# A change to a kernel

A Trainium2 kernel in Tile for eight cores. Each change is traced through the code before it is run; then its result is given, and at the end why.

## The inputs

From the reference program:

~~~python
D_MODEL = 1024
BATCH = 1
SEQ = 1024
DEPTH = 2
N_META = 16
HEAD_DIM = 64
A_Q_HEADS = D_MODEL // HEAD_DIM
A_KV_HEADS = A_Q_HEADS // 4
IDX_HEADS = 8
IDX_DIM = 64
B_HEADS = D_MODEL // HEAD_DIM
D_FF = 4 * D_MODEL
BLOCK = 128
TOPK_MAX = 256
ROPE_THETA = 10000.0
EPS = 1e-6
N_A = DEPTH // 2
N_B = DEPTH - N_A
A_Q_W = A_Q_HEADS * HEAD_DIM
A_KV_W = A_KV_HEADS * HEAD_DIM
IDX_Q_W = IDX_HEADS * IDX_DIM
A_SPLITS = (A_Q_W, A_Q_W + A_KV_W, A_Q_W + 2 * A_KV_W,
            A_Q_W + 2 * A_KV_W + IDX_Q_W, A_Q_W + 2 * A_KV_W + IDX_Q_W + IDX_DIM)
A_IN_W = A_SPLITS[-1] + IDX_HEADS
B_W = B_HEADS * HEAD_DIM
KV_IN_W = 2 * B_W + B_HEADS
kernel_name = "yoco_dsa_fox_hybrid"
_drawn_inputs = setup_float32
def setup_float32(seed: int = 0) -> dict:
    key = jax.random.key(0)
    ks = jax.random.split(key, 18)
    def dense(k, shape, fan_in, scale=1.0):
        return jax.random.normal(k, shape, jnp.float32) * (scale * fan_in ** -0.5)
    def gain(k, shape):
        return 1.0 + 0.02 * jax.random.normal(k, shape, jnp.float32)
    kv_kv = dense(ks[11], (D_MODEL, 2 * B_W), D_MODEL)
    kv_f = dense(ks[17], (D_MODEL, B_HEADS), D_MODEL, 0.25)
    return {
        "x": jax.random.normal(ks[0], (BATCH, SEQ, D_MODEL), jnp.float32),
        "meta_tokens": jax.random.normal(ks[1], (N_META, D_MODEL), jnp.float32),
        "attn_norm": gain(ks[2], (DEPTH, D_MODEL)),
        "mlp_norm": gain(ks[3], (DEPTH, D_MODEL)),
        "mlp_w1": dense(ks[4], (DEPTH, D_MODEL, D_FF), D_MODEL),
        "mlp_w2": dense(ks[5], (DEPTH, D_FF, D_MODEL), D_FF),
        "a_w_in": dense(ks[6], (N_A, D_MODEL, A_IN_W), D_MODEL),
        "a_q_gain": gain(ks[7], (N_A, HEAD_DIM)),
        "a_k_gain": gain(ks[8], (N_A, HEAD_DIM)),
        "a_w_out": dense(ks[9], (N_A, A_Q_W, D_MODEL), A_Q_W),
        "kv_norm": gain(ks[10], (D_MODEL,)),
        "kv_w": jnp.concatenate([kv_kv, kv_f], axis=1),
        "kv_f_bias": jax.random.uniform(ks[12], (B_HEADS,), jnp.float32, 1.0, 4.0),
        "kv_k_gain": gain(ks[13], (HEAD_DIM,)),
        "b_w_q": dense(ks[14], (N_B, D_MODEL, B_W), D_MODEL),
        "b_q_gain": gain(ks[15], (N_B, HEAD_DIM)),
        "b_w_out": dense(ks[16], (N_B, B_W, D_MODEL), B_W),
    }
def setup_float32(seed=0):
    import zlib
    import numpy as np
    out = dict(_drawn_inputs(seed))
    spreads = {}
    factors = {'attn_norm': 3.578,
     'a_q_gain': 8.0,
     'a_k_gain': 8.0,
     'kv_norm': 8.0,
     'kv_k_gain': 8.0,
     'b_q_gain': 8.0}
    for name, (base, spread) in spreads.items():
        noise = np.random.default_rng([zlib.crc32(name.encode()), seed]).standard_normal(out[name].shape)
        drawn = base * np.exp(spread * noise) if base else spread * noise
        out[name] = __import__('jax').numpy.asarray(drawn.astype(out[name].dtype))
    for name, factor in factors.items():
        out[name] = (out[name] * factor).astype(out[name].dtype)
    return out
def setup_inputs():
    return {k: jnp.asarray(v).astype(jnp.bfloat16) for k, v in setup_float32(0).items()}
~~~

## The kernel

This version passes the check below. Parts that the changes do not touch are left out, as marked.

~~~python
from contextlib import ExitStack
import numpy as np
from concourse import mybir
import concourse.bass as bass
F16 = mybir.dt.float16
BF = mybir.dt.bfloat16
F32 = mybir.dt.float32
ALU = mybir.AluOpType
ACT = mybir.ActivationFunctionType
AX = mybir.AxisListType
G8 = [list(range(8))]
DBG = None
EPS = 1e-6
NEG = -1e9
NIT = 8
def input_shard_spec():
    return {}
def _tables():
# ... lines 19 to 42 left out
    blk = np.kron(np.eye(2), np.ones((64, 64))).astype(np.float32) / 64.0
    maskT = np.where(p[:, None] > p[None, :], NEG, 0.0).astype(np.float32)
    mats = np.stack([perm, blk, maskT, maskT.T], axis=1)
    return cs, rw, np.ascontiguousarray(mats)
def kernel(tc, ins, outs):
    nc = tc.nc
    V, S, PL, PE = nc.vector, nc.scalar, nc.gpsimd, nc.tensor
# ... lines 50 to 53 left out
    eye_d = nc.inline_tensor(np.eye(128, dtype=np.float32))
# ... lines 55 to 60 left out
    with ExitStack() as ctx:
# ... lines 62 to 67 left out
        def wload(dst, src, after=None):
            i = nc.sync.dma_start(out=dst, in_=src)
            if len(wchain) >= 2:
                dep(i, wchain[-2], "pace")
            if after is not None:
                dep(i, after, "gate")
            wchain.append(i)
            return i
# ... lines 76 to 82 left out
        eye = eyet[:]
        nc.scalar.dma_start(out=eye, in_=eye_d[:, :])
# ... lines 85 to 91 left out
        wrows = win[0].rearrange("(c p) n -> p c n", p=128)
        nc.sync.dma_start(out=wkiwi[:], in_=wrows[:, :, 2048:2120])
# ... lines 94 to 98 left out
        for hh in range(2):
            nc.sync.dma_start(out=wIv[:, :, 256 * hh : 256 * hh + 256], in_=wrows[:, :, 1536 + 256 * hh : 1792 + 256 * hh])
        rwt = pp.tile([128, 6], F32, name="rwt")
        nc.gpsimd.dma_start(out=rwt[:], in_=rw_d[bass.ds(pid, 1), :, :])
# ... lines 103 to 108 left out
        wKVv = wKV[:].rearrange("p (c n) -> p c n", c=8)
        nc.sync.dma_start(out=wKVv[:, :, 0:256], in_=wrows[:, :, 1024:1280])
        wQ = [wtile(), wtile()]
# ... lines 112 to 114 left out
        def load_w1(l, b, pool="a", after=None):
            t = wtile(pool)
            v = t[:].rearrange("p (c n) -> p c n", c=8)
            wload(v, ins["mlp_w1"][l].rearrange("(c p) n -> p c n", p=128)[:, :, 512 * b : 512 * b + 512], after)
            return v
        def load_w2(l, b, pool="a", after=None):
            t = wtile(pool)
            v = t[:].rearrange("p (f n) -> p f n", f=4)
            wload(v, ins["mlp_w2"][l].rearrange("(f p) n -> p f n", p=128)[:, 4 * b : 4 * b + 4, :], after)
            return v
        def pin(i):
            return tc.keep_in_program_order(i)
# ... lines 127 to 131 left out
        V.tensor_copy(eyeb[:], eye)
# ... lines 133 to 139 left out
        V.memset(epst[:], EPS)
# ... lines 141 to 143 left out
        eyeeps = pp.tile([128, 128], F32, name="eyeeps")
# ... lines 145 to 149 left out
        iot = pp.tile([128, 1040], F32, name="iot")
        def rsqrt_act(dst, src, n, scale=1.0, bias=None):
            S.activation(dst, src, ACT.Ln, scale=scale, bias=epst[:n, :] if bias is None else bias)
            S.activation(dst, dst, ACT.Exp, scale=-0.5)
        with tc.sbuf_pool(name="L0", bufs=1) as p0:
            oT = p0.tile([128, 8, 130], F16, name="oT")
            kT = p0.tile([128, 4, 1040], F16, name="kT")
            vaug = p0.tile([128, 9, 4, 128], F16, name="vaug")
            qhi = p0.tile([128, 16, 130], F16, name="qhi")
            q2 = p0.tile([68, 16, 130], F16, name="q2")
            B = p0.tile([128, 1040], BF, name="B")
            vmall = p0.tile([16, 256], F16, name="vmall")
            k2 = p0.tile([68, 4, 1040], F16, name="k2")
            with tc.sbuf_pool(name="L0i", bufs=1) as pi, tc.psum_pool(name="psA", bufs=4) as ps:
                kiall = pi.tile([128, 8, 260], F16, name="kiall")
                kall = pi.tile([128, 8, 520], F16, name="kall")
                vall = pi.tile([128, 8, 256], F16, name="vall")
                with tc.collective(replica_groups=G8, shared_outs=[kiall[:], kall[:], vall[:], vmall[:]], sems=4) as cc:
                    wps = ps.tile([128, 512], F32, name="wps", tag="sm")
# ... lines 169 to 172 left out
                    jk = pi.tile([128, 1040], BF, name="jk", tag="jk", bufs=2)
                    S.activation(jk[:, 0:1024], xn[:], ACT.Square, accum_out=s2[:, 0:1])
                    jk2 = pi.tile([128, 1040], BF, name="jk2", tag="jk", bufs=2)
                    V.scalar_tensor_tensor(jk2[0:2, 0:1024], xm[:], 1.0, xm[:], ALU.mult, ALU.mult, accum_out=s2[0:2, 1:2])
                    gps = ps.tile([128, 16], BF, name="gps", tag="sm")
                    PE.transpose(gps[:], growA[:], eyeb[0:16, 0:16])
                    V.tensor_copy(gA[:], gps[:])
                    xps = ps.tile([128, 8, 128], BF, name="xps", tag="sm")
                    for c in range(8):
                        PE.transpose(xps[:, c, :], xn[:, c * 128 : (c + 1) * 128], eyeb[:])
                    xmps = ps.tile([128, 8, 2], BF, name="xmps", tag="sm")
# ... lines 184 to 187 left out
                    S.copy(xT[:, 4:8, 0:128], xps[:, 4:8, :])
                    vr = pi.tile([128, 2, 2], F32, name="vr")
                    nt = pi.tile([128, 2], F32, name="nt")
                    dgv = pi.tile([128, 2, 130], F32, name="dgv")
                    PL.memset(dgv[:, :, 128:130], 0.0)
                    def rstat(w_):
                        a = slice(w_, w_ + 1)
                        V.tensor_scalar(vr[:, 0, a], s2[:, a], 1.0 / 1024.0, EPS, ALU.mult, ALU.add)
                        S.activation(vr[:, 1, a], vr[:, 0, a], ACT.Ln)
                        S.activation(vr[:, 1, a], vr[:, 1, a], ACT.Exp, scale=-0.5)
                        V.tensor_tensor(nt[:, a], vr[:, 1, a], vr[:, 1, a], ALU.mult)
                        V.tensor_tensor(nt[:, a], nt[:, a], vr[:, 0, a], ALU.mult)
                        V.tensor_scalar(nt[:, a], nt[:, a], -0.5, 1.5, ALU.mult, ALU.add)
                        V.tensor_tensor(vr[:, 1, a], vr[:, 1, a], nt[:, a], ALU.mult)
                    rstat(0)
                    xhl = pi.tile([128, 2, 8, 130], BF, name="xhl")
                    for c in range(8):
                        S.activation(xhl[:, 0, c, :], xT[:, c, :], ACT.Copy, scale=gA[:, c : c + 1])
                        V.scalar_tensor_tensor(xhl[:, 1, c, :], xT[:, c, :], gA[:, c : c + 1], xhl[:, 0, c, :], ALU.mult, ALU.subtract)
                        if c == 1:
                            rstat(1)
# ... lines 209 to 214 stand in the diff
                            for hl in range(2):
                                i_ = PE.matmul(dst, lhsT=w[:, c, col0 : col0 + ncol], rhs=xhl[:, hl, c, 0:n], start=c == 0 and hl == 0, stop=c == 7 and hl == 1)
                                if pin_ and first is None:
                                    pin(i_)
                                first = first or i_
                        return first
                    kips = ps.tile([64, 130], F32, name="kips", tag="sm")
                    proj(kips[:], wkiwi, 0, 64, 130)
                    vps = ps.tile([128, 2, 130], F32, name="vps", tag="sm")
                    PE.matmul(vps[:], lhsT=onesf[:], rhs=dgv[:], start=True, stop=True)
                    bc = pi.tile([128, 2, 130], F32, name="bc")
                    V.tensor_copy(bc[:], vps[:])
                    vbc, rbc = bc[:, 0, :], bc[:, 1, :]
                    ki32 = pi.tile([64, 130], F32, name="ki32")
                    V.tensor_tensor(ki32[:], kips[:], rbc[0:64, :], ALU.mult)
                    kirot = ps.tile([64, 130], F32, name="kirot", tag="sm")
                    PE.matmul(kirot[:], lhsT=perm[0:64, 0:64], rhs=ki32[:], start=True, stop=True)
                    kia = pi.tile([64, 130], F32, name="kia")
# ... lines 233 to 235 left out
                    V.tensor_tensor(kia[:], kia[:], kib[:], ALU.add)
                    kicat = pi.tile([128, 2, 130], F16, name="kicat")
                    V.tensor_copy(kicat[0:64, 0, :], kia[:])
                    S.copy(kicat[64:128, 0, :], kia[:])
                    V.tensor_tensor(kicat[0:64, 1, :], kia[:], kicat[0:64, 0, :], ALU.subtract)
                    V.tensor_copy(kicat[64:128, 1, :], kicat[0:64, 1, :])
                    inc = cc.remote_dma_broadcast_einops(kiall[:], kicat[:].rearrange("p a f -> p (a f)"), remote_sem=cc.sems[0], repeat="R p f -> S p R f")
                    cc.wait_inc(cc.sems[0], inc, acquire=[kiall[:]])
                    wips = ps.tile([128, 8], F32, name="wips", tag="sm")
# ... lines 245 to 250 left out
                    S.activation(sg[:], wips[:], ACT.Sign)
                    wis = pi.tile([128, 8], F32, name="wis")
                    S.copy(wis[:], wips[:])
# ... lines 254 to 256 left out
                    for p_ in range(2):
                        qp = ps.tile([128, 2, 128], F32, name="qips", tag="lp")
# ... lines 259 to 261 left out
                        S.copy(t_[:], qp[:])
                        qi32.append(t_)
                    for p_ in range(2):
                        qirot = ps.tile([128, 2, 128], F32, name="qirot", tag="lp")
# ... lines 266 to 270 left out
                        V.tensor_tensor(qia[:], qia[:], qib[:], ALU.add)
                        js = slice(2 * p_, 2 * p_ + 2)
                        S.copy(qih[:, js, :], qia[:])
                        V.tensor_tensor(qil[:, js, :], qia[:], qih[:, js, :], ALU.subtract)
                    class Grp:
                        pass
                    def q_proj(n_, chunks, w, E=None):
                        G = Grp()
                        m_ = len(chunks)
                        G.m, G.a = m_, chunks[0]
                        G.p = ps.tile([128, 3, 130], F32, name="qps", tag="sm")
                        for jj, j in enumerate(chunks):
                            proj(G.p[:, jj, :], w[j // 4], 128 * (j % 4), 128, 130, n_ == "q")
                        G.raw = pi.tile([128, 3, 130], F32, name="raw", tag="raw", bufs=3)
                        G.sqt = pi.tile([128, 3, 130], F32, name="sqt", tag="sqt", bufs=3)
                        return G
                    def q_evac(G, g, tag):
                        m_ = G.m
                        pin(S.activation(G.sqt[:, 0:m_, :], G.p[:, 0:m_, :], ACT.Square))
                        pin(S.activation(G.raw[:, 0:m_, :], G.p[:, 0:m_, :], ACT.Copy, scale=g))
                        G.st = ps.tile([128, 3, 130], F32, name="nst", tag=tag)
                        PE.matmul(G.st[:, 0:m_, :], lhsT=blk, rhs=G.sqt[:, 0:m_, :], start=True, stop=False)
                        PE.matmul(G.st[:, 0:m_, :], lhsT=eyeeps[:], rhs=vbc.unsqueeze(1).to_broadcast([128, m_, 130]), start=False, stop=True)
                    def q_norm(G, tag):
                        m_ = G.m
                        scl = G.sqt
                        pin(S.activation(scl[:, 0:m_, :], G.st[:, 0:m_, :], ACT.Ln))
                        pin(S.activation(scl[:, 0:m_, :], scl[:, 0:m_, :], ACT.Exp, scale=-0.5))
                        pin(PL.tensor_tensor(G.raw[:, 0:m_, :], G.raw[:, 0:m_, :], scl[:, 0:m_, :], ALU.mult))
                        G.rt = ps.tile([128, 3, 130], F32, name="nrt", tag=tag)
                        PE.matmul(G.rt[:, 0:m_, :], lhsT=perm, rhs=G.raw[:, 0:m_, :], start=True, stop=True)
                    def q_rope(G):
                        m_ = G.m
                        raw, scl = G.raw[:, 0:m_, :], G.sqt[:, 0:m_, :]
                        pin(S.copy(scl, G.rt[:, 0:m_, :]))
                        pin(PL.tensor_tensor(raw, raw, cst[:, 0:1, :].to_broadcast([128, m_, 130]), ALU.mult))
                        pin(PL.tensor_tensor(scl, scl, cst[:, 1:2, :].to_broadcast([128, m_, 130]), ALU.mult))
                        pin(PL.tensor_tensor(raw, raw, scl, ALU.add))
                    gps2 = ps.tile([128, 28], BF, name="gps2", tag="sm")
                    PE.transpose(gps2[:], grow[:], eyeb[0:28, 0:28])
# ... lines 311 to 319 stand in the diff
                    q_norm(gk, "sm")
                    q_rope(gk)
                    kcat = pi.tile([128, 4, 130], F16, name="kcat")
                    kr = gk.raw[:, 0:2, :]
                    k16 = pi.tile([128, 2, 130], F16, name="k16")
                    pin(PL.tensor_copy(k16[:], kr))
                    for e in range(2):
                        pin(PL.tensor_copy(kcat[0:64, e::2, :], k16[64 * e : 64 * e + 64, :, :]))
# ... lines 328 to 341 stand in the diff
                    lpm = [ps.tile([128, 4, 16], F32, name="lpm%d" % e, tag="lp") for e in range(2)]
# ... lines 343 to 360 stand in the diff
                                pin(S.activation(rl[:], lp[e][:], ACT.Relu, scale=aw[:, h : h + 1]))
                                if h == 0:
# ... lines 363 to 371 stand in the diff
                    wO = [wtile(), wtile()]
                    for b in range(2):
# ... lines 374 to 486 stand in the diff
                pin(S.activation(neyeb[:], eye, ACT.Copy, scale=-1.0))
                pin(S.copy(blkb[:], blk))
                pin(S.copy(fb[:], fbb[:]))
            wp2 = ctx.enter_context(tc.sbuf_pool(name="wpool2", bufs=5, side="right"))
            wpools["b"] = wp2
            w2 += [load_w2(0, b, "b") for b in range(0, 5)]
            with tc.sbuf_pool(name="L0a", bufs=2) as pa, tc.psum_pool(name="psB", bufs=2) as ps:
                eye4 = pa.tile([128, 4, 128], BF, name="eye4", bufs=1)
                V.tensor_copy(eye4[:], eyeb[:].unsqueeze(1).to_broadcast([128, 4, 128]))
                junk = pa.tile([128, 1024], BF, name="junk", bufs=1)
                def max_pass(g):
                    m4 = pa.tile([128, 4], F32, name="m4")
                    msp = ps.tile([128, 4, 16], F32, name="msp", tag="st", bufs=6)
                    for hh in range(4):
                        PE.matmul(msp[:, hh, :], lhsT=qhi[:, 4 * g + hh, 0:128], rhs=kT[:, g, 0:16], start=True, stop=True)
                    mt = pa.tile([128, 4, 16], F32, name="mt")
                    V.tensor_tensor(mt[:], msp[:], B[:, 0:16].unsqueeze(1).to_broadcast([128, 4, 16]), ALU.add)
                    mt2 = pa.tile([128, 4], F32, name="mt2")
                    V.tensor_reduce(mt2[:], mt[:], AX.X, ALU.max)
                    for hh in range(4):
                        for a in range(2):
                            sp = ps.tile([128, 512], F32, name="sp", tag="st", bufs=6)
                            PE.matmul(sp[:], lhsT=qhi[:, 4 * g + hh, 0:128], rhs=kT[:, g, 16 + 512 * a : 528 + 512 * a], start=True, stop=True)
                            prev = mt2 if a == 0 else m4
                            V.tensor_tensor_reduce(out=junk[:, 0:512], in0=sp[:], in1=B[:, 16 + 512 * a : 528 + 512 * a], scale=1.0, scalar=prev[:, hh : hh + 1], op0=ALU.add, op1=ALU.max, accum_out=m4[:, hh : hh + 1])
# ... lines 512 to 518 left out
                    V.tensor_tensor(q2[64:68, 4 * g : 4 * g + 4, 0:128], mtp[:].unsqueeze(1).to_broadcast([4, 4, 128]), eyet[0:4, 0:4].unsqueeze(2).to_broadcast([4, 4, 128]), ALU.mult)
                def attend(g):
                    pv = ps.tile([128, 4, 128], F32, name="pv", tag="pv", bufs=2)
                    for ch in range(9):
# ... lines 523 to 528 left out
                        PE.matmul(sv, lhsT=kT[:, g, c0 : c0 + nk], rhs=qhi[:, 4 * g : 4 * g + 4, q0:128], start=True, stop=False)
                        PE.matmul(sv, lhsT=B[:, c0 : c0 + nk], rhs=eye4[:, :, q0:128], start=False, stop=False)
                        PE.matmul(sv, lhsT=k2[:, g, c0 : c0 + nk], rhs=q2[:, 4 * g : 4 * g + 4, q0:128], start=False, stop=True)
                        pt = pa.tile([128, 4, 128], BF, name="pt", bufs=4)
                        S.activation(pt[0:nk, :, q0:128], sv, ACT.Exp)
                        PE.matmul(pv[:, :, q0:128], lhsT=vaug[0:nk, ch, g, :], rhs=pt[0:nk, :, q0:128], start=ch == 0, stop=ch == 8)
# ... lines 535 to 537 left out
                    S.activation(rl4[:], rl4[:], ACT.Exp, scale=-1.0)
                    for e in range(2):
                        V.tensor_tensor(oT[64 * e : 64 * e + 64, 2 * g : 2 * g + 2, 0:128], pv[0:64, e::2, :], rl4[:, e::2, :], ALU.mult)
                def meta_queries():
                    mm = pa.tile([8, 16], F32, name="mm")
                    V.tensor_scalar(mm[:], iot[0:8, 0:16], rwt[0:8, 3:4], NEG, ALU.is_gt, ALU.mult)
                    qmh = pa.tile([128, 32], F16, name="qmh")
                    V.tensor_copy(qmh[:].rearrange("p (h t) -> p h t", t=2), qhi[:, :, 128:130])
                    qml = pa.tile([64, 32], F16, name="qml")
                    V.tensor_copy(qml[:].rearrange("p (h t) -> p h t", t=2), q2[0:64, :, 128:130])
                    psm = ps.tile([8, 4, 16], F32, name="psm", tag="st", bufs=6)
                    for g in range(4):
                        PE.matmul(psm[:, g, :], lhsT=qmh[:, 8 * g : 8 * g + 8], rhs=kT[:, g, 0:16], start=True, stop=False)
                        PE.matmul(psm[:, g, :], lhsT=qml[:, 8 * g : 8 * g + 8], rhs=kT[0:64, g, 0:16], start=False, stop=True)
                    sm = pa.tile([8, 4, 16], F32, name="sm")
                    V.tensor_tensor(sm[:], psm[:], mm[:].unsqueeze(1).to_broadcast([8, 4, 16]), ALU.add)
                    mxm = pa.tile([8, 4], F32, name="mxm")
                    V.tensor_reduce(mxm[:], sm[:], AX.X, ALU.max)
                    V.tensor_tensor(sm[:], sm[:], mxm[:].unsqueeze(2).to_broadcast([8, 4, 16]), ALU.subtract)
                    S.activation(sm[:], sm[:], ACT.Exp)
                    V.tensor_reduce(mxm[:], sm[:], AX.X, ALU.add)
                    V.reciprocal(mxm[:], mxm[:])
                    pmn = pa.tile([8, 4, 16], F16, name="pmn")
                    V.tensor_tensor(pmn[:], sm[:], mxm[:].unsqueeze(2).to_broadcast([8, 4, 16]), ALU.mult)
# ... lines 562 to 567 left out
                    for g in range(4):
                        PE.matmul(pvm[:, g, :, :], lhsT=vmall[:, 64 * g : 64 * g + 64], rhs=pmts[:, g, :], start=True, stop=True)
# ... lines 570 to 577 left out
                if DBG:
                    DBG(tc, "oT", oT[:]); DBG(tc, "kT", kT[:]); DBG(tc, "qhi", qhi[:]); DBG(tc, "B", B[:])
                for a in range(0, 8, 2):
# ... lines 581 to 584 left out
                    V.tensor_tensor(hT[:, a : a + 2, :], op[:], xT[:, a : a + 2, :], ALU.add)
# ... lines 586 to 613 left out
        def load_cols(src):
            r_ = []
            for b in range(2):
                t = wtile()
                tv = t[:].rearrange("p (c n) -> p c n", c=8)
                wload(tv, src[:, :, 512 * b : 512 * b + 512])
                r_.append(tv)
# ... lines 621 to 625 left out
        for b in range(2):
            wload(wO1[b][:].rearrange("p (c n) -> p c n", c=4), ins["b_w_out"][0].rearrange("(c p) n -> p c n", p=128)[:, 4 * b : 4 * b + 4, :])
        with tc.sbuf_pool(name="M0", bufs=1) as pm, tc.psum_pool(name="psC", bufs=4) as ps:
            zT = mlp_up(pm, ps, 0, 130, w1)
            for a in range(0, 8, 2):
# ... lines 631 to 634 left out
                V.tensor_tensor(hT[:, a : a + 2, :], yp[:], hT[:, a : a + 2, :], ALU.add)
        if DBG:
            DBG(tc, "hT1", hT[:])
        with tc.sbuf_pool(name="L1", bufs=1) as p1:
            kall = p1.tile([128, 8, 130], F16, name="kall1")
            qall = p1.tile([128, 8, 128], F16, name="qall1")
            vall = p1.tile([128, 8, 130], F16, name="vall1")
# ... lines 642 to 646 left out
            PL.memset(va1[:], 1.0)
# ... lines 648 to 651 left out
            PL.memset(sel48[:], 0.0)
            for hl in range(2):
                V.tensor_scalar(sel48[32 * hl : 32 * hl + 16, :], rwt[0:16, 4:6], 16.0, None, ALU.mult)
            PL.memset(one16[:], 1.0)
            cbt = p1.tile([128, 2, 1040], F32, name="cbt")
            nck = p1.tile([128, 9, 2], F32, name="nck")
            with tc.collective(replica_groups=G8, shared_outs=[kall[:], qall[:], vall[:], lall[:], oall[:]], sems=5) as cc:
                with tc.sbuf_pool(name="L1a", bufs=1) as pa, tc.psum_pool(name="psD", bufs=3) as ps:
# ... lines 660 to 667 left out
                    def projT(dst, w, j, src, n):
                        for c in range(8):
                            PE.matmul(dst, lhsT=w[j // 4][:, c, 128 * (j % 4) : 128 * (j % 4) + 128], rhs=src[:, c, 0:n], start=c == 0, stop=c == 7)
                    def qkproj(w, src, n, g, send):
                        for grp in ((0, 1, 2), (3, 4, 5), (6, 7)):
                            m_ = len(grp)
                            kp = ps.tile([128, 3, 130], F32, name="kp1", tag="mm")
                            for jj, j in enumerate(grp):
                                projT(kp[:, jj, 0:n], w, j, src, n)
# ... lines 677 to 696 left out
                    inc = cc.remote_dma_broadcast_einops(lall[:], ab[:], remote_sem=cc.sems[3], repeat="R p f -> S p R f")
                    cc.wait_inc(cc.sems[3], inc, acquire=[lall[:]])
                    inc = cc.remote_dma_broadcast_einops(kall[:], ksend[:], remote_sem=cc.sems[0], rearrange="R p S f -> S p R f")
                    cc.wait_inc(cc.sems[0], inc, acquire=[kall[:]])
                    qsend = pa.tile([128, 8, 128], F16, name="qsend")
                    qkproj(wQ1, uq, 128, g8q[:], qsend)
                    inc = cc.remote_dma_broadcast_einops(qall[:], qsend[:], remote_sem=cc.sems[1], rearrange="R p S f -> S p R f")
                    cc.wait_inc(cc.sems[1], inc, acquire=[qall[:]])
                    vsend = pa.tile([128, 8, 130], F16, name="vsend")
                    for grp in ((0, 1, 2), (3, 4, 5), (6, 7)):
                        m_ = len(grp)
# ... lines 708 to 711 left out
                    inc = cc.remote_dma_broadcast_einops(vall[:], vsend[:], remote_sem=cc.sems[2], rearrange="R p S f -> S p R f")
                    cc.wait_inc(cc.sems[2], inc, acquire=[vall[:]])
                    def order(dst, src, meta=True):
                        if meta:
                            i_ = V.tensor_copy(dst[:, 16:1040].rearrange("p (k R i) -> p k R i", k=8, R=8), src[:, :, 0:128].rearrange("p R (k i) -> p k R i", k=8))
# ... lines 717 to 757 left out
                with tc.sbuf_pool(name="L1b", bufs=2) as pa, tc.psum_pool(name="psE", bufs=2) as ps:
# ... lines 759 to 825 left out
                    inc = cc.remote_dma_broadcast_einops(oall[:], osend[:], remote_sem=cc.sems[4], rearrange="R p S f -> S p R f")
                    cc.wait_inc(cc.sems[4], inc, acquire=[oall[:]])
# ... lines 828 to 838 left out
        with tc.sbuf_pool(name="M1", bufs=1) as pm, tc.psum_pool(name="psG", bufs=3) as ps:
# ... lines 840 to 842 left out
            with tc.collective(replica_groups=G8, shared_outs=[yall[:]], sems=len(pieces)) as cc:
# ... lines 844 to 851 left out
                for pi_, (a, b) in enumerate(pieces):
# ... lines 853 to 857 left out
                    inc = cc.remote_dma_broadcast_einops(yv[pi_], ys[:, 0 : b - a], remote_sem=cc.sems[pi_], repeat="R p f -> S p R f")
                    cc.wait_inc(cc.sems[pi_], inc, acquire=[yv[pi_]])
                    for k in range(8):
                        (nc.sync if k % 2 else nc.scalar).dma_start(out=ov[k, :, :, a:b], in_=yv[pi_][16 * k : 16 * k + 16])
~~~

## The check

Each version is built for the chip and then run in the instruction-level simulator with its race detector on. The run must end, and the outputs must be finite and agree with the reference within bounds. A version can fail by a data race, a semaphore race, a deadlock, NaN or inf, wrong values, a read of memory that it has not written, or a refusal by the build. The simulator fills memory that was never written with NaN and refuses most reads of bytes that still belong to an earlier tile. Tile gives a tile its slot at its first write; tiles of one tag take their slots in the order in which the code first writes them, while other ready work may be reordered; a deadlock over slots is found when the kernel is built.

## Change 1, to the kernel above

~~~diff
--- before.py
+++ after.py
@@ -209,6 +209,11 @@
                     for w_ in range(2):
                         V.tensor_scalar(dgv[:, w_, 0:128], eye, vr[:, w_, 0:1], None, ALU.mult)
                         V.tensor_scalar(dgv[0:2, w_, 128:130], eyet[0:2, 0:2], vr[0:2, w_, 1:2], None, ALU.mult)
+                    PL.tensor_scalar(eyeeps[:], eye, EPS, 1.0, ALU.mult, ALU.mult)
+                    PL.iota(iot[:], [[1, 1040]], base=0, channel_multiplier=0, allow_small_or_imprecise_dtypes=True)
+                    PL.memset(vaug[:], 1.0)
+                    cb = pi.tile([128, 1040], BF, name="cb")
+                    V.tensor_scalar(cb[:], iot[:], rwt[:, 0:1], -1e30, ALU.is_gt, ALU.mult)
                     def proj(dst, w, col0, ncol, n, pin_=False):
                         first = None
                         for c in range(8):
@@ -311,9 +316,6 @@
                     S.copy(gB[:], gps2[:])
                     g8 = pi.tile([128, 1], F32, name="g8")
                     S.activation(g8[:], gB[:, 24:25], ACT.Copy, scale=0.125)
-                    PL.tensor_scalar(eyeeps[:], eye, EPS, 1.0, ALU.mult, ALU.mult)
-                    PL.iota(iot[:], [[1, 1040]], base=0, channel_multiplier=0, allow_small_or_imprecise_dtypes=True)
-                    PL.memset(vaug[:], 1.0)
                     PL.memset(k2[64:68, :, :], 64.0)
                     gk = q_proj("k", (0, 1), [wKVv])
                     q_evac(gk, gB[:, 25:26], "sm")
@@ -328,14 +330,11 @@
                         pin(PL.tensor_tensor(kcat[64:128, e::2, :], kr[64 * e : 64 * e + 64, :, :], k16[64 * e : 64 * e + 64, :, :], ALU.subtract))
                     inc = cc.remote_dma_broadcast_einops(kall[:], kcat[:].rearrange("p g t -> p (g t)"), remote_sem=cc.sems[1], repeat="R p f -> S p R f")
                     cc.wait_inc(cc.sems[1], inc, acquire=[kall[:]])
-                    def reorder(eng, dst, src, a):
-                        i_ = eng.tensor_copy(dst[:, 16:1040].rearrange("p (k R i) -> p k R i", k=8, R=8), src[:, :, a : a + 128].rearrange("p R (k i) -> p k R i", k=8))
-                        eng.tensor_copy(dst[:, 0:16].rearrange("p (R i) -> p R i", R=8), src[:, :, a + 128 : a + 130])
-                        return i_
-                    kih = pi.tile([128, 1040], F16, name="kih")
-                    kil = pi.tile([128, 1040], F16, name="kil")
-                    g_ki = reorder(V, kih, kiall, 0)
-                    reorder(V, kil, kiall, 130)
+                    for g in range(4):
+                        pin(PL.tensor_copy(kT[:, g, 16:1040].rearrange("p (k R i) -> p k R i", k=8, R=8), kall[:, :, 130 * g : 130 * g + 128].rearrange("p R (k i) -> p k R i", k=8)))
+                        pin(PL.tensor_copy(kT[:, g, 0:16].rearrange("p (R i) -> p R i", R=8), kall[:, :, 130 * g + 128 : 130 * g + 130]))
+                    nc.sync.dma_start(out=k2[0:64, :, :], in_=kT[0:64, :, :])
+                    kih, kil = [(kiall[:, :, a : a + 128].rearrange("p R (k i) -> p k R i", k=8), kiall[:, :, a + 128 : a + 130]) for a in (0, 130)]
                     accw = pi.tile([128, 1048], F32, name="accw")
                     acc = accw[:, 0:1040]
                     terms = ((qih, kih), (qih, kil), (qil, kih))
@@ -343,18 +342,25 @@
                     for j in range(4):
                         for i_, (qq, kk) in enumerate(terms):
                             for e in range(2):
-                                PE.matmul(lpm[e][:, j, :], lhsT=qq[64 * e : 64 * e + 64, j, :], rhs=kk[64 * e : 64 * e + 64, 0:16], start=i_ == 0, stop=i_ == 2)
+                                g_ki = PE.matmul(lpm[e][:, j, :], lhsT=qq[64 * e : 64 * e + 64, j, :], rhs=kk[1][64 * e : 64 * e + 64], start=i_ == 0, stop=i_ == 2)
                     lr = pi.tile([128, 8, 16], F32, name="lr")
                     for e in range(2):
                         V.tensor_scalar(lr[:, e::2, :], lpm[e][:], 0.0, None, ALU.max)
                     V.tensor_tensor(lr[:], lr[:], wis[:].unsqueeze(2).to_broadcast([128, 8, 16]), ALU.mult)
                     V.tensor_reduce(acc[:, 0:16], lr[:].rearrange("p h k -> p k h"), AX.X, ALU.add)
+                    for b in range(2):
+                        wload(wQ[b][:].rearrange("p (c n) -> p c n", c=8), wrows[:, :, 512 * b : 512 * b + 512], g_ki)
+                    wload(wKVv[:, :, 256:512], wrows[:, :, 1280:1536])
+                    wQv = [w_[:].rearrange("p (c n) -> p c n", c=8) for w_ in wQ]
+                    gq = []
                     for j in range(4):
                         for a in (0, 512):
+                            if j == 3 and a == 0:
+                                gq.append(q_proj("q", (0, 1, 2), wQv))
                             lp = [ps.tile([128, 512], F32, name="lp%d" % e, tag="lp") for e in range(2)]
                             for i_, (qq, kk) in enumerate(terms):
                                 for e in range(2):
-                                    PE.matmul(lp[e][:], lhsT=qq[64 * e : 64 * e + 64, j, :], rhs=kk[64 * e : 64 * e + 64, 16 + a : 528 + a], start=i_ == 0, stop=i_ == 2)
+                                    PE.matmul(lp[e][:], lhsT=qq[64 * e : 64 * e + 64, j, :], rhs=kk[0][64 * e : 64 * e + 64, a // 128 : a // 128 + 4], start=i_ == 0, stop=i_ == 2)
                             for e in range(2):
                                 h = 2 * j + e
                                 rl = pi.tile([128, 512], F32, name="rl", tag="t4", bufs=3)
@@ -363,9 +369,6 @@
                                     V.tensor_scalar(acc[:, 16 + a : 528 + a], rl[:], sg[:, 0:1], None, ALU.mult)
                                 else:
                                     V.scalar_tensor_tensor(acc[:, 16 + a : 528 + a], rl[:], sg[:, h : h + 1], acc[:, 16 + a : 528 + a], ALU.mult, ALU.add)
-                    wload(wKVv[:, :, 256:512], wrows[:, :, 1280:1536], g_ki)
-                    for b in range(2):
-                        wload(wQ[b][:].rearrange("p (c n) -> p c n", c=8), wrows[:, :, 512 * b : 512 * b + 512])
                     wload(wf[:], kvr[:, :, 2048:2064])
                     wload(fbb[:], ins["kv_f_bias"].rearrange("(h o) -> h o", o=1))
                     wload(mats[:, 2:4, :], mats_d[:, 2:4, :])
@@ -374,113 +377,104 @@
                         wload(wO[b][:].rearrange("p (c n) -> p c n", c=4), ins["a_w_out"][0].rearrange("(c p) n -> p c n", p=128)[:, 4 * b : 4 * b + 4, :])
                     w1 = [load_w1(0, b) for b in range(8)]
                     w2 = []
-                    wQv = [w_[:].rearrange("p (c n) -> p c n", c=8) for w_ in wQ]
-                    gq = [q_proj("q", ch_, wQv) for ch_ in ((0, 1, 2), (3, 4, 5), (6, 7))]
+                    gq += [q_proj("q", ch_, wQv) for ch_ in ((3, 4, 5), (6, 7))]
                     vs = pi.tile([128, 256], F16, name="vs")
                     vms = pi.tile([2, 256], F16, name="vms")
                     vev = []
                     def v_evac():
                         for (d_, p_, s_) in vev:
                             pin(S.activation(d_, p_, ACT.Copy, scale=s_))
+                        inc = cc.remote_dma_broadcast_einops(vall[:], vs[:], remote_sem=cc.sems[2], repeat="R (k i) f -> S (R i) k f", sizes=dict(k=8, i=16))
+                        cc.wait_inc(cc.sems[2], inc, acquire=[vall[:]])
+                        inc = cc.remote_dma_broadcast_einops(vmall[:], vms[:], remote_sem=cc.sems[3], repeat="R p f -> S (R p) f")
+                        cc.wait_inc(cc.sems[3], inc, acquire=[vmall[:]])
                     for (dst, a, b, n, col) in ((vs, 0, 128, 128, 0), (vms, 128, 130, 2, 1)):
                         vp = ps.tile([128, 256], F32, name="vp", tag="lp")
                         for c in range(8):
                             for hl in range(2):
                                 PE.matmul(vp[0:n, :], lhsT=xhl[:, hl, c, a:b], rhs=wKVv[:, c, 256:512], start=c == 0 and hl == 0, stop=c == 7 and hl == 1)
                         vev.append((dst[:], vp[0:n, :], vr[0:n, 1, col : col + 1]))
-                    v_evac()
-                    inc = cc.remote_dma_broadcast_einops(vall[:], vs[:], remote_sem=cc.sems[2], repeat="R (k i) f -> S (R i) k f", sizes=dict(k=8, i=16))
-                    cc.wait_inc(cc.sems[2], inc, acquire=[vall[:]])
-                    inc = cc.remote_dma_broadcast_einops(vmall[:], vms[:], remote_sem=cc.sems[3], repeat="R p f -> S (R p) f")
-                    cc.wait_inc(cc.sems[3], inc, acquire=[vmall[:]])
-                def q_write(G):
-                    m_ = G.m
-                    for e in range(2):
-                        qs = slice(2 * G.a + e, 2 * (G.a + m_), 2)
-                        src = G.raw[64 * e : 64 * e + 64, 0:m_, :]
-                        pin(PL.tensor_copy(qhi[64 * e : 64 * e + 64, qs, :], src))
-                        pin(PL.tensor_tensor(q2[0:64, qs, :], src, qhi[64 * e : 64 * e + 64, qs, :], ALU.subtract))
-                def q_dup(G):
-                    m_ = G.m
-                    for e in range(2):
-                        qs = slice(2 * G.a + e, 2 * (G.a + m_), 2)
-                        pin(S.copy(qhi[64 - 64 * e : 128 - 64 * e, qs, :], G.raw[64 * e : 64 * e + 64, 0:m_, :]))
-                def reord(g):
-                    pin(reorder(PL, kT[:, g, :], kall, 130 * g))
-                hooks = {
-                    0: [lambda: q_evac(gq[2], g8[:], "lp"), lambda: reord(0), lambda: reord(1), lambda: reord(2), lambda: reord(3)],
-                    1: [lambda: q_norm(gq[0], "sm")],
-                    2: [lambda: q_norm(gq[1], "sm")],
-                    3: [lambda: q_norm(gq[2], "sm")],
-                    4: [lambda: q_rope(gq[0])],
-                    5: [lambda: q_rope(gq[1]), lambda: q_write(gq[0])],
-                    6: [lambda: q_rope(gq[2]), lambda: q_write(gq[1])],
-                    7: [lambda: q_dup(gq[0]), lambda: q_write(gq[2])],
-                }
-                q_evac(gq[0], g8[:], "lp")
-                q_evac(gq[1], g8[:], "lp")
-                cb = pi.tile([128, 1040], BF, name="cb", tag="jk", bufs=2)
-                PL.tensor_scalar(cb[:], iot[:], rwt[:, 0:1], -1e30, ALU.is_gt, ALU.mult)
-                lo = pi.tile([128, 1], F32, name="lo")
-                V.tensor_reduce(lo[:], acc, AX.X, ALU.min)
-                sc = pi.tile([128, 1048], F32, name="sc")
-                V.memset(sc[:, 1040:1048], 3e30)
-                mx = pi.tile([128, 1], F32, name="mx")
-                V.tensor_tensor_reduce(out=sc[:, 0:1040], in0=acc, in1=cb[:], scale=1.0, scalar=-3e38, op0=ALU.add, op1=ALU.max, accum_out=mx[:])
-                w0 = pi.tile([128, 1], F32, name="w0")
-                V.tensor_tensor(w0[:], mx[:], lo[:], ALU.subtract)
-                V.tensor_scalar(w0[:], w0[:], 1.0001, 1e-20, ALU.mult, ALU.add)
-                wst = pi.tile([128, NIT, 2], F32, name="wst")
-                wk1 = pi.tile([128, NIT, 2], F32, name="wk1")
-                for it in range(NIT):
-                    f = 3.0 ** -(it + 1)
-                    PL.memset(wst[:, it, 0:1], f)
-                    PL.memset(wst[:, it, 1:2], 2 * f)
-                    PL.memset(wk1[:, it, :], f)
-                V.tensor_scalar(wst[:], wst[:], w0[:], None, ALU.mult)
-                V.tensor_scalar(wk1[:], wk1[:], w0[:], None, ALU.mult)
-                tt = pi.tile([128, 2], F32, name="tt", tag="tt", bufs=2)
-                V.tensor_scalar(tt[:], wst[:, 0, :], lo[:], None, ALU.add)
-                jA = pi.tile([128, 1040], BF, name="jA", tag="jk", bufs=2)
-                jB = pi.tile([128, 1040], BF, name="jB", tag="jk", bufs=2)
-                for it in range(NIT):
-                    cnt = pi.tile([128, 2], F32, name="cnt", tag="cnt", bufs=2)
-                    V.tensor_scalar(jA[:], sc[:, 0:1040], tt[:, 0:1], -256.0, ALU.is_lt, ALU.add, accum_out=cnt[:, 0:1])
-                    pin(S.activation(jB[:], sc[:, 0:1040], ACT.Sign, scale=-1.0, bias=tt[:, 1:2], accum_out=cnt[:, 1:2]))
-                    for hk in hooks.get(it, []):
-                        hk()
-                    cj = pi.tile([128, 2], F32, name="cj", tag="cj", bufs=2)
-                    step = pi.tile([128, 1], F32, name="step", tag="step", bufs=2)
-                    V.scalar_tensor_tensor(cj[:], cnt[:], 528.0, wk1[:, it, :], ALU.is_lt, ALU.mult, accum_out=step[:])
-                    if it + 1 < NIT:
-                        tt = pi.tile([128, 2], F32, name="tt", tag="tt", bufs=2)
-                        V.tensor_scalar(tt[:], wst[:, it + 1, :], step[:], lo[:], ALU.add, ALU.add)
-                    lo2 = pi.tile([128, 1], F32, name="lo2", tag="lo2", bufs=2)
-                    V.tensor_tensor(lo2[:], lo[:], step[:], ALU.add)
-                    lo = lo2
-                hi = pi.tile([128, 1], F32, name="hi")
-                V.tensor_scalar(hi[:], lo[:], wk1[:, NIT - 1, 0:1], rwt[:, 2:3], ALU.add, ALU.min)
-                m1 = pi.tile([128, 1040], BF, name="m1", tag="jk", bufs=2)
-                chi = pi.tile([128, 1], F32, name="chi")
-                V.tensor_scalar(m1[:], sc[:, 0:1040], hi[:], 0.0, ALU.is_ge, ALU.add, accum_out=chi[:])
-                mw = pi.tile([128, 1040], BF, name="mw", tag="jk", bufs=2)
-                V.tensor_scalar(mw[:], m1[:], -NEG, NEG, ALU.mult, ALU.add)
-                V.scalar_tensor_tensor(sc[:, 0:1040], m1[:], -2e30, sc[:, 0:1040], ALU.mult, ALU.add)
-                v8 = pi.tile([128, 8], F32, name="v8")
-                V.max(v8[:], sc[:, 0:1040])
-                r8 = pi.tile([128, 1], F32, name="r8")
-                V.tensor_scalar(r8[:], chi[:], -1.0, 256.0, ALU.mult, ALU.add)
-                V.tensor_tensor(r8[:], r8[:], rwt[:, 1:2], ALU.min)
-                g8v = pi.tile([128, 8], F32, name="g8v")
-                V.tensor_scalar(g8v[:], iot[:, 0:8], r8[:], 6e30, ALU.is_ge, ALU.mult)
-                V.scalar_tensor_tensor(v8[:], g8v[:], -3e30, v8[:], ALU.add, ALU.max)
-                s3 = accw
-                V.match_replace(s3[:], v8[:], sc[:], 9e30)
-                V.scalar_tensor_tensor(B[:], s3[:, 0:1040], 5e30, mw[:], ALU.is_lt, ALU.mult)
-                q_dup(gq[1])
-                q_dup(gq[2])
-                for g in range(4):
-                    pin(S.copy(k2[0:64, g, :], kT[0:64, g, :]))
+                    def q_write(G):
+                        m_ = G.m
+                        for e in range(2):
+                            qs = slice(2 * G.a + e, 2 * (G.a + m_), 2)
+                            src = G.raw[64 * e : 64 * e + 64, 0:m_, :]
+                            pin(PL.tensor_copy(qhi[64 * e : 64 * e + 64, qs, :], src))
+                            pin(PL.tensor_tensor(q2[0:64, qs, :], src, qhi[64 * e : 64 * e + 64, qs, :], ALU.subtract))
+                    def q_dup(G):
+                        m_ = G.m
+                        for e in range(2):
+                            qs = slice(2 * G.a + e, 2 * (G.a + m_), 2)
+                            pin(S.copy(qhi[64 - 64 * e : 128 - 64 * e, qs, :], G.raw[64 * e : 64 * e + 64, 0:m_, :]))
+                    hooks = {
+                        0: [lambda: q_evac(gq[1], g8[:], "lp")],
+                        1: [lambda: q_norm(gq[0], "sm"), lambda: q_evac(gq[2], g8[:], "lp")],
+                        2: [lambda: q_norm(gq[1], "sm")],
+                        3: [lambda: q_rope(gq[0]), lambda: q_norm(gq[2], "sm")],
+                        4: [lambda: v_evac(), lambda: q_write(gq[0])],
+                        5: [lambda: q_rope(gq[1]), lambda: q_write(gq[1])],
+                        6: [lambda: q_rope(gq[2]), lambda: q_write(gq[2])],
+                        7: [lambda: q_dup(gq[0])],
+                    }
+                    q_evac(gq[0], g8[:], "lp")
+                    lo = pi.tile([128, 1], F32, name="lo")
+                    V.tensor_reduce(lo[:], acc, AX.X, ALU.min)
+                    sc = pi.tile([128, 1048], F32, name="sc")
+                    V.memset(sc[:, 1040:1048], 3e30)
+                    mx = pi.tile([128, 1], F32, name="mx")
+                    V.tensor_tensor_reduce(out=sc[:, 0:1040], in0=acc, in1=cb[:], scale=1.0, scalar=-3e38, op0=ALU.add, op1=ALU.max, accum_out=mx[:])
+                    w0 = pi.tile([128, 1], F32, name="w0")
+                    V.tensor_tensor(w0[:], mx[:], lo[:], ALU.subtract)
+                    V.tensor_scalar(w0[:], w0[:], 1.0001, 1e-20, ALU.mult, ALU.add)
+                    wst = pi.tile([128, NIT, 2], F32, name="wst")
+                    wk1 = pi.tile([128, NIT, 2], F32, name="wk1")
+                    for it in range(NIT):
+                        f = 3.0 ** -(it + 1)
+                        PL.memset(wst[:, it, 0:1], f)
+                        PL.memset(wst[:, it, 1:2], 2 * f)
+                        PL.memset(wk1[:, it, :], f)
+                    V.tensor_scalar(wst[:], wst[:], w0[:], None, ALU.mult)
+                    V.tensor_scalar(wk1[:], wk1[:], w0[:], None, ALU.mult)
+                    tt = pi.tile([128, 2], F32, name="tt", tag="tt", bufs=2)
+                    V.tensor_scalar(tt[:], wst[:, 0, :], lo[:], None, ALU.add)
+                    jA = pi.tile([128, 1040], BF, name="jA", tag="jk", bufs=2)
+                    jB = pi.tile([128, 1040], BF, name="jB", tag="jk", bufs=2)
+                    for it in range(NIT):
+                        cnt = pi.tile([128, 2], F32, name="cnt", tag="cnt", bufs=2)
+                        V.tensor_scalar(jA[:], sc[:, 0:1040], tt[:, 0:1], -256.0, ALU.is_lt, ALU.add, accum_out=cnt[:, 0:1])
+                        pin(S.activation(jB[:], sc[:, 0:1040], ACT.Sign, scale=-1.0, bias=tt[:, 1:2], accum_out=cnt[:, 1:2]))
+                        for hk in hooks.get(it, []):
+                            hk()
+                        cj = pi.tile([128, 2], F32, name="cj", tag="cj", bufs=2)
+                        step = pi.tile([128, 1], F32, name="step", tag="step", bufs=2)
+                        V.scalar_tensor_tensor(cj[:], cnt[:], 528.0, wk1[:, it, :], ALU.is_lt, ALU.mult, accum_out=step[:])
+                        if it + 1 < NIT:
+                            tt = pi.tile([128, 2], F32, name="tt", tag="tt", bufs=2)
+                            V.tensor_scalar(tt[:], wst[:, it + 1, :], step[:], lo[:], ALU.add, ALU.add)
+                        lo2 = pi.tile([128, 1], F32, name="lo2", tag="lo2", bufs=2)
+                        V.tensor_tensor(lo2[:], lo[:], step[:], ALU.add)
+                        lo = lo2
+                    hi = pi.tile([128, 1], F32, name="hi")
+                    V.tensor_scalar(hi[:], lo[:], wk1[:, NIT - 1, 0:1], rwt[:, 2:3], ALU.add, ALU.min)
+                    m1 = pi.tile([128, 1040], BF, name="m1", tag="jk", bufs=2)
+                    chi = pi.tile([128, 1], F32, name="chi")
+                    V.tensor_scalar(m1[:], sc[:, 0:1040], hi[:], 0.0, ALU.is_ge, ALU.add, accum_out=chi[:])
+                    mw = pi.tile([128, 1040], BF, name="mw", tag="jk", bufs=2)
+                    V.tensor_scalar(mw[:], m1[:], -NEG, NEG, ALU.mult, ALU.add)
+                    V.scalar_tensor_tensor(sc[:, 0:1040], m1[:], -2e30, sc[:, 0:1040], ALU.mult, ALU.add)
+                    v8 = pi.tile([128, 8], F32, name="v8")
+                    V.max(v8[:], sc[:, 0:1040])
+                    r8 = pi.tile([128, 1], F32, name="r8")
+                    V.tensor_scalar(r8[:], chi[:], -1.0, 256.0, ALU.mult, ALU.add)
+                    V.tensor_tensor(r8[:], r8[:], rwt[:, 1:2], ALU.min)
+                    g8v = pi.tile([128, 8], F32, name="g8v")
+                    V.tensor_scalar(g8v[:], iot[:, 0:8], r8[:], 6e30, ALU.is_ge, ALU.mult)
+                    V.scalar_tensor_tensor(v8[:], g8v[:], -3e30, v8[:], ALU.add, ALU.max)
+                    s3 = accw
+                    V.match_replace(s3[:], v8[:], sc[:], 9e30)
+                    V.scalar_tensor_tensor(B[:], s3[:, 0:1040], 5e30, mw[:], ALU.is_lt, ALU.mult)
+                    q_dup(gq[1])
+                    q_dup(gq[2])
                 PL.tensor_copy(vaug[:, 1:9, :, 0:64], vall[:].rearrange("p k (g d) -> p k g d", g=4))
                 PL.tensor_copy(vaug[0:16, 0, :, 0:64], vmall[:].rearrange("p (g d) -> p g d", g=4))
                 pin(S.copy(eyeh[:], eye))
~~~

### Trace

1. Hunks in order.
 (a) `eyeeps`, `iot` and `vaug` fills move up, before `proj`. `cb` gets its own tag in `pi` (BF, 2080 B per partition) and moves from PL to V.
 (b) The old places of those three PL lines are emptied.
 (c) `reorder`, `kih` and `kil` go. kT is filled from `kall` on PL at once, `k2[0:64]` by a sync DMA, and `kih`/`kil` become pairs of views of `kiall`.
 (d) The index matmuls read those views. `g_ki` is now a PE instruction. The `wQ` and second `wKV` loads move up, and `q_proj` of chunks 0–2 sits at j=3, a=0 (tag `sm`).
 (e) The old loads go.
 (f) `v_evac` with both v broadcasts (sems 2, 3) moves into hook 4. The search moves inside the collective block, the hooks are reshuffled, and the `reord` hooks and the `k2` copies go.

2. Early fills. `cb` reads `iot`, which `PL.iota(iot[:], ...)` writes two lines above, and `rwt`, loaded by `nc.gpsimd.dma_start(out=rwt[:], ...)`. `eyeeps` reads `eye`, loaded by the scalar-queue DMA. All writers precede under the same names. The bf16 output of a two-op `tensor_scalar` on V is legal in SBUF. Space: `cb` adds 2080 B, while `kih` and `kil` drop 2×2080 B, so `pi` shrinks. Tag `jk` now has jk, jk2, jA, jB, m1, mw over two slots. m1 comes after the loop that last uses jA, and mw after jB, so both slots are free.

3. Do the views give the same columns as the old reorder? The old destination column was 16 + 128k + 16R + i, from `src[:, R, a + 16k + i]`. The view is [128, k=8, R=8, i=16]. For a=0, `a // 128 : a // 128 + 4` is k 0..3, columns 16..527; for a=512 it is k 4..7, columns 528..1039. That is 4·8·16 = 512 elements, one PSUM bank of fp32. The meta view is [128, 8, 2], 16 elements in (R, i) order, as before. For the low part a=130, meta columns are 258:260, inside the 260-wide row. Every later step (260 or 16 elements) stays within the partition, so dim 0 alone selects partitions, as the Trainium skill's SBUF page requires.

4. Does a matmul accept a flat output of 512 against a [4, 8, 16] moving view? The element counts agree, and three free dims fit the operand's 4-D layout. The printed kernel already has `PE.matmul(pvm[:, g, :, :], ..., rhs=pmts[:, g, :])`, whose sides are indexed with different ranks, though the definitions are left out. Nothing printed shows a refusal. Both operands start at partition 0 or 64, and e=0 and e=1 go to separate tiles, hence separate banks.

5. Who orders PE's direct read of `kiall` after arrival? `cc.wait_inc(cc.sems[0], inc, acquire=[kiall[:]])` names the tile, and PE now stands where V's copies stood as tracked readers. For kT, `acquire=[kall[:]]` precedes the PL copies. kT columns 0..15 and 16..1039 are written for all four g before the DMA reads `kT[0:64, :, :]`, and Tile carries that dependency. The DMA copies [64, 4, 1040] fp16 to the same shape. `k2[64:68]` comes from the memset on disjoint partitions, so all 68 rows read in `attend` are written.

6. Could the sync queue close a cycle? The k2 DMA waits for the PL copies, which wait for peers' k. Each core's own k send precedes its own kT copies and needs only `kcat`. The `wQ` loads wait for `g_ki`, the last meta matmul (j=3, i_=2, e=1), which needs `kiall` and `qih`/`qil` but not `wQ`. `q_proj` at j=3 then waits for `wQ`. No edge returns.

7. Tag `sm`, four slots. The k group's tiles drain through `q_rope(gk)`. gq0.p, gq1.p and gq2.p take three; rt0 (hook 1) takes the fourth. rt1 (hook 2) can use gq0.p's slot, drained by the pinned `q_evac(gq[0])` before the loop; rt2 (hook 3) uses gq1.p's, drained in hook 0. The `raw` and `sqt` tags have three slots for gk, gq0, gq1, gq2; the fourth needs gk's, whose last readers are rope and the `kcat` writes, long before.

8. Tag `lp`, four slots, is tighter, because vp tiles now stay live until hook 4. First writes after the loop: vp(vs), vp(vms), st0 (before the search), st1 (hook 0), st2 (hook 1). The first four fill all slots. Does st2 have to wait for vp? That would be fatal: hook 3's pinned `Ln` of st2 stands on ScalarE before hook 4's pinned evacuation of vp. Hook 1 reads `[lambda: q_norm(gq[0], "sm"), lambda: q_evac(gq[2], ...)]`: the Ln of st0 comes first, and it is st0's last reader. Slots come from a free pool, so st2 can take st0's slot rather than vp's. The Ln of st0 in hook 1, ahead of hook 3's Ln of st2, closes this one.

9. ScalarE program order through the hooks: Sign0, Square/Copy of gq1; Sign1, Ln/Exp of gq0, Square/Copy of gq2; Sign2, Ln/Exp of gq1; Sign3, copy of rt0, Ln/Exp of gq2; Sign4, two vp copies; Sign5, copy of rt1; Sign6, copy of rt2; Sign7, dup of gq0. rt0 needs only PL's product from hook 1, and each later operand likewise comes from an earlier hook or from before the loop. Sign of the next trip needs `tt` from V, which needs the present counts only. No cycle appears.

10. Data in the hooks: rope of gq0 (3) precedes write (4), gq1 rope and write share hook 5 in that order, gq2 the same in 6. `q_dup` of gq0 is in 7 and the others follow the loop. Each fills the half of `qhi` that `q_write` leaves, so all halves are written before `max_pass`.

11. V broadcasts: sems[2] and sems[3] each still have one increment and one wait; `v_evac` is called once, in trip 4 of 8. Its copies into `vs` and `vms` precede the sends. `vaug` and `vmall` readers follow the block and both acquires. vp's matmuls read columns 256:512 of `wKVv`, loaded by the moved wload before them. The `vaug` memset of 1.0 still precedes its v copies.

12. Removed names: `reorder` was used for kih, kil and `reord`, all gone. `wQv` is defined before the loop that uses it, and `gq = []` before the append. PSUM flags: each index group runs start to stop in its bank before the next; q chunks in one bank follow one another.

13. Weighing: no certain fault found. The riskiest new access is st2's slot in `lp` while both vp tiles are live, closed by `q_norm(gq[0])` in hook 1 standing before `q_norm(gq[2])` in hook 3. Collective internals and the weight pool's size are left out. The forecast is a pass.

Verdict before the run: it passes the check (chance of passing: 77 in 100).

### Result

The version passed the check.

## Why change 1 passed

A near version read memory that it had not written, or went out of bounds:

~~~text
concourse.bass_interp.WorkerFailure: Worker process crashed during simulation: 1 (exit code 1), 2 (exit code 1), 3 (exit code 1), 4 (exit code 1), 5 (exit code 1), 6 (exit code 1), 7 (exit code 1), 8 (exit code 1)
Worker 1 raised RuntimeError: Attempt to read data for sbuf tensor iot_163 (id: 35) accessed memory that's uninitialized
(The other workers' errors are in this exception's `raised`, and on stderr.)
~~~

From that version to this one:

~~~diff
--- before.py
+++ after.py
@@ -210,4 +210,7 @@
                         V.tensor_scalar(dgv[:, w_, 0:128], eye, vr[:, w_, 0:1], None, ALU.mult)
                         V.tensor_scalar(dgv[0:2, w_, 128:130], eyet[0:2, 0:2], vr[0:2, w_, 1:2], None, ALU.mult)
+                    PL.tensor_scalar(eyeeps[:], eye, EPS, 1.0, ALU.mult, ALU.mult)
+                    PL.iota(iot[:], [[1, 1040]], base=0, channel_multiplier=0, allow_small_or_imprecise_dtypes=True)
+                    PL.memset(vaug[:], 1.0)
                     cb = pi.tile([128, 1040], BF, name="cb")
                     V.tensor_scalar(cb[:], iot[:], rwt[:, 0:1], -1e30, ALU.is_gt, ALU.mult)
@@ -314,7 +317,4 @@
                     g8 = pi.tile([128, 1], F32, name="g8")
                     S.activation(g8[:], gB[:, 24:25], ACT.Copy, scale=0.125)
-                    PL.tensor_scalar(eyeeps[:], eye, EPS, 1.0, ALU.mult, ALU.mult)
-                    PL.iota(iot[:], [[1, 1040]], base=0, channel_multiplier=0, allow_small_or_imprecise_dtypes=True)
-                    PL.memset(vaug[:], 1.0)
                     PL.memset(k2[64:68, :, :], 64.0)
                     gk = q_proj("k", (0, 1), [wKVv])
@@ -349,4 +349,7 @@
                     V.tensor_tensor(lr[:], lr[:], wis[:].unsqueeze(2).to_broadcast([128, 8, 16]), ALU.mult)
                     V.tensor_reduce(acc[:, 0:16], lr[:].rearrange("p h k -> p k h"), AX.X, ALU.add)
+                    for b in range(2):
+                        wload(wQ[b][:].rearrange("p (c n) -> p c n", c=8), wrows[:, :, 512 * b : 512 * b + 512], g_ki)
+                    wload(wKVv[:, :, 256:512], wrows[:, :, 1280:1536])
                     wQv = [w_[:].rearrange("p (c n) -> p c n", c=8) for w_ in wQ]
                     gq = []
@@ -367,7 +370,4 @@
                                 else:
                                     V.scalar_tensor_tensor(acc[:, 16 + a : 528 + a], rl[:], sg[:, h : h + 1], acc[:, 16 + a : 528 + a], ALU.mult, ALU.add)
-                    wload(wKVv[:, :, 256:512], wrows[:, :, 1280:1536], g_ki)
-                    for b in range(2):
-                        wload(wQ[b][:].rearrange("p (c n) -> p c n", c=8), wrows[:, :, 512 * b : 512 * b + 512])
                     wload(wf[:], kvr[:, :, 2048:2064])
                     wload(fbb[:], ins["kv_f_bias"].rearrange("(h o) -> h o", o=1))
~~~

The place that could most easily have broken is `cb`. The change takes its mask out of the search phase and computes it before `proj`, on the Vector engine, from `iot`. Tile records dependencies in the order in which the code issues instructions, so a read traced ahead of its only writer has no writer to wait for. In the passing version `PL.iota(iot[:], [[1, 1040]], ...)` stands three lines above `V.tensor_scalar(cb[:], iot[:], rwt[:, 0:1], -1e30, ALU.is_gt, ALU.mult)`, so Tile orders the Pool write before the Vector read.

The near version kept the iota in its old place, after the `g8` activation, and read `iot` first. Its message names exactly that tensor: `iot_163 ... accessed memory that's uninitialized`.

The same near version also issued `q_proj("q", (0, 1, 2), wQv)` inside the j loop while the `wQ` loads stood after that loop, so the first q matmuls were traced before the load of their weights. The vp matmuls come later than the `wKVv` load in both versions. The passing version puts those loads ahead of the loop. The message does not name `wQ`; the run stopped at `iot`.

The rule, that a read must be traced after its writer, comes from the code's order and the message.

On a chip. No chip run of this version is shown, and a pass in the simulator leaves that open.

The trace in hindsight. The forecast was right. Step 2 decided it: it names the `PL.iota` line above `cb` as the writer, which the near run confirms. Step 6 covers a second moved writer by following `wQ` from `g_ki` to `q_proj`, and step 11 covers the moved `wKVv` load. Step 2 says `PL.iota` is "two lines above" `cb`; that is false: `PL.memset(vaug[:], 1.0)` and the `cb = pi.tile` line stand between, so it is three. Step 13 ranks `st2` in `lp` as the riskiest access; the pass settles that doubt, and the doubt over the view operands in step 4. Step 4 leans on `pvm`, whose definition is left out, and step 8 on a general slot rule.

To carry over. When a computation or matmul is moved earlier in a Tile kernel, check for each operand, constants and weight tiles alike, that the fill or load moved ahead of it too.
